# A change to a kernel

A Trainium2 kernel in Tile. Each change is traced through the code before it is run; then its result is given, and at the end why.

## The inputs

From the reference program:

~~~python
D_MODEL = 1024
BATCH = 1
SEQ = 512
DEPTH = 1
N_HEADS_A = 8
HEAD_DIM_A = 64
N_IDX_HEADS = 16
IDX_DIM = 64
TOPK_MAX = 256
N_HEADS_B = 8
QK_NOPE_DIM = 64
QK_ROPE_DIM = 32
V_DIM_B = 64
Q_LORA = 384
KV_LORA = 256
D_MIX = N_HEADS_A * HEAD_DIM_A + N_HEADS_B * V_DIM_B
D_FF = 2816
ROPE_THETA = 10000.0
EPS = 1e-6
Q_BLOCK = 128
PROJ_SIZES = (
    N_HEADS_A * HEAD_DIM_A,
    HEAD_DIM_A,
    HEAD_DIM_A,
    N_IDX_HEADS * IDX_DIM,
    IDX_DIM,
    N_IDX_HEADS,
    Q_LORA,
    KV_LORA,
    QK_ROPE_DIM,
)
D_PROJ = sum(PROJ_SIZES)
CTX_LEN = 256
GRID_W = 64
D_CONV = 1024
CONV_W = 3
N_Q_HEADS = 8
N_KV_HEADS = 2
HEAD_DIM = 128
GROUP = N_Q_HEADS // N_KV_HEADS
N_MOD = 9
Q_W = N_Q_HEADS * HEAD_DIM
KV_W = N_KV_HEADS * HEAD_DIM
PIECE_WIDTHS = (D_CONV, D_CONV, D_CONV, Q_W, KV_W, KV_W, 2 * D_MODEL)
D_IN = int(sum(PIECE_WIDTHS))
SPLITS = tuple(int(s) for s in np.cumsum(PIECE_WIDTHS)[:-1])
_drawn_inputs = setup_inputs
def setup_inputs(seed=0):
    out = dict(first_inputs(seed))
    for name, value in second_inputs(seed + 1).items():
        if name != "x":
            out[name + "_2"] = value
    return out
def setup_inputs(seed=0):
    import zlib
    import numpy as np
    out = dict(_drawn_inputs(seed))
    spreads = {}
    factors = {'g_q_lat': 5.279,
     'g_kv_lat': 3.717,
     'ctx_2': 8.0,
     'c_ctx_2': 3.475,
     'b_mod_2': 2.702,
     'norm1_g_2': 3.57,
     'norm3_g_2': 3.589,
     'q_norm_g_2': 8.0,
     'k_norm_g_2': 8.0}
    for name, (base, spread) in spreads.items():
        noise = np.random.default_rng([zlib.crc32(name.encode()), seed]).standard_normal(out[name].shape)
        drawn = base * np.exp(spread * noise) if base else spread * noise
        out[name] = __import__('jax').numpy.asarray(drawn.astype(out[name].dtype))
    for name, factor in factors.items():
        out[name] = (out[name] * factor).astype(out[name].dtype)
    return out
~~~

## The kernel

This version passes the check below. Parts that the changes do not touch are left out, as marked.

~~~python
import numpy as np
import concourse.bass as bass
import concourse.bacc as bacc
import concourse.tile as tile
from concourse import mybir
from concourse.bass_utils import run_bass_kernel_spmd
F32 = mybir.dt.float32
F32R = mybir.dt.float32r
AF = mybir.ActivationFunctionType
OP = mybir.AluOpType
AX = mybir.AxisListType
PS = bass.MemoryType.PSUM
D = 1024
S = 512
C = 256
KT = 8
FF = 22
EPS = 1e-6
NEG = -1e30
LOW = -3e38
GONE = -3.4e38
THETA = 10000.0
CH = 8
PARTS1 = [11, 11]
PARTS2 = [8, 7, 7]
VEC = {}
_n = 0
for _name, _w in (("g_ffn1", 8), ("g_mix", 8), ("g_ffn2", 8), ("g_final", 8), ("norm1", 8),
                  ("norm2", 8), ("norm3", 8), ("final", 8), ("b_mod", 72), ("conv0", 8),
                  ("conv1", 8), ("conv2", 8), ("q_lat", 3), ("kv_lat", 2), ("qA", 1), ("qB", 1),
                  ("kA", 1), ("kB", 1)):
    VEC[_name] = _n
    _n += _w
NVEC = _n
TABLES = ["ca", "sa", "ck", "sk", "cb", "sb", "cx", "sx"]
def tables():
    def ang(pos, dim_exp):
        inv = (THETA ** (-dim_exp)).astype(np.float32)
        return (pos.astype(np.float32)[None, :] * inv[:, None]).astype(np.float32)
    def cs(a):
        a = a.astype(np.float64)
        return np.cos(a).astype(np.float32), np.sin(a).astype(np.float32)
    pos = np.arange(S)
    a64 = ang(pos, np.arange(0, 64, 2) / 64.0)
    a32 = ang(pos, np.arange(0, 32, 2) / 32.0)
    inv = np.arange(32) / 32.0
    ax = np.concatenate([ang(pos // 64, inv), ang(pos % 64, inv)])
    k = np.concatenate([a64, a64, a32, np.zeros((48, S), np.float32)])
    out = []
    for a in (np.tile(a64, (4, 1)), k, np.tile(a32, (8, 1)), np.tile(ax, (2, 1))):
        out += list(cs(a))
    return np.ascontiguousarray(np.stack(out))
def blocks(w):
    k, f = w.shape
    return w.reshape(k // 128, 128, f // 128, 128).transpose(2, 0, 1, 3)
def pack(i):
    out = []
    n = [0]
    def add(b):
        b = b.reshape(-1, 128, 128)
        out.append(b)
        n[0] += len(b)
    def align(m):
        r = -n[0] % m
        if r:
            add(np.zeros((r, 128, 128), np.float32))
    def cols(w, idx):
        idx = np.asarray(idx)
        g = w[:, np.maximum(idx, 0)]
        if (idx < 0).any():
            g = np.where(idx >= 0, g, np.float32(0))
        return g
    def ffn(gate, up, down, parts, twice=False):
        g, u, d = blocks(gate), blocks(up), blocks(down)
        f0 = 0
        for n, p in enumerate(parts):
            f = f0
            if n == 0:
                for _ in range(2 if twice else 1):
                    add(np.stack([g[0], u[0], g[1], u[1]], 1))
                f = 2
            for f in range(f, f0 + p):
                add(g[f])
                add(u[f])
            for _ in range(2 if twice and n == len(parts) - 1 else 1):
                for m in range(KT):
                    add(d[m, f0:f0 + p])
            f0 += p
        align(CH)
    R = lambda a, m: list(range(a, a + m))
    ffn(i["w1_gate"][0], i["w1_up"][0], i["w1_down"][0], PARTS1)
    w = i["w_in"][0]
    qa, ka, va, qi, ki, wi, cq, ckv, kr = [int(v) for v in np.cumsum([0, 512, 64, 64, 1024, 64, 16, 384, 256])]
    for e in range(2):
        add(blocks(cols(w, R(ki + 32 * e, 32) + R(ka + 32 * e, 32) + R(kr + 16 * e, 16)
                        + ([-1] * 16 if e else R(wi, 16)) + R(va + 32 * e, 32))))
    def pairs(base, m):
        for p in range(m):
            for e in range(2):
                add(blocks(cols(w, sum([R(base + 64 * (4 * p + h) + 32 * e, 32) for h in range(4)], []))))
    pairs(qi, 4)
    add(blocks(w[:, cq:cq + 384]))
    add(blocks(w[:, ckv:ckv + 256]))
    wi_ = i["w_in"][0]
    def qaproj(p, e):
        add(blocks(cols(wi_, sum([R(qa + 64 * (4 * p + h) + 32 * e, 32) for h in range(4)], []))))
    qaproj(0, 0)
    w = i["w_uq"][0]
    for e in range(2):
        add(blocks(cols(w, sum([R(96 * h + 64 + 16 * e, 16) for h in range(8)], []))))
    qaproj(0, 1)
    wkv = i["w_ukv"][0]
    d = blocks(i["w_out"][0])
    def mla(p):
        add(blocks(cols(w, R(96 * 2 * p, 64) + R(96 * (2 * p + 1), 64))))
        add(blocks(cols(wkv, R(128 * 2 * p, 64) + R(128 * (2 * p + 1), 64))))
        if p % 2 == 0:
            align(2)
            add(blocks(cols(wkv, sum([R(128 * (2 * p + h) + 64, 64) for h in range(4)], []))).transpose(1, 0, 2, 3))
    def wout(h, m):
        add(d[m, 4 * h:4 * h + 4])
    for t in ORDER1:
        {"mla": mla, "wout": wout, "qa": qaproj}[t[1]](*t[2:])
    align(CH)
    ffn(i["w2_gate"][0], i["w2_up"][0], i["w2_down"][0], PARTS1)
    w = i["ffn1_w_in_2"][0]
    ffn(w[:, :2816], w[:, 2816:], i["ffn1_w_out_2"][0], PARTS2, True)
    w = i["w_in_2"][0]
    q0, k0, v0, g0 = 3072, 4096, 4352, 4608
    def half(base, e):
        return sum([R(base + 128 * h + 64 * a + 32 * e, 32) for h in range(2) for a in range(2)], [])
    for _ in range(2):
        for e in range(2):
            add(blocks(cols(w, half(k0, e))))
        add(blocks(w[:, v0:v0 + 256]).transpose(1, 0, 2, 3))
    wb = blocks(w)
    for what, m, e in ORDER2:
        if what == "conv":
            add(wb[(8, 16, 0)[e] + m])
        else:
            add(blocks(cols(w, half(q0 + 256 * m, e))))
    bc, ba = blocks(i["w_branch_conv_2"][0]), blocks(i["w_branch_attn_2"][0])
    gt = g0 // 128
    for m in range(KT):
        add(wb[gt + m])
        add(bc[m])
        add(wb[gt + 8 + m])
        add(ba[m])
    add(blocks(i["w_out_2"][0]))
    w = i["ffn2_w_in_2"][0]
    ffn(w[:, :2816], w[:, 2816:], i["ffn2_w_out_2"][0], PARTS1)
    align(CH)
    a = np.concatenate(out)
    return np.ascontiguousarray(a.reshape(-1, CH, 128, 128).transpose(0, 2, 1, 3)).reshape(-1, 128, CH * 128)
ORDER1 = [(-1, "mla", 0), (-1, "qa", 1, 0), (-1, "qa", 1, 1), (0, "mla", 1), (1, "mla", 2), (2, "mla", 3)]
ORDER1 += [(10 + _m, "wout", 1, _m) for _m in range(8)] + [(99, "wout", 0, _m) for _m in range(8)]
ORDER2 = [("q", _p, _e) for _p in range(4) for _e in range(2)] + [("conv", _m, _e) for _m in range(8) for _e in range(3)]
def host(i):
    f = lambda a: np.asarray(a)
    i = {k: f(v) for k, v in i.items()}
    col = lambda a: a.reshape(-1, 128).T
    vec = np.zeros((128, NVEC), np.float32)
    def put(name, a):
        a = np.asarray(a)
        vec[:, VEC[name]:VEC[name] + a.shape[1]] = a
    for name, key in (("g_ffn1", "g_ffn1"), ("g_mix", "g_mix"), ("g_ffn2", "g_ffn2"), ("norm1", "norm1_g_2"),
                      ("norm2", "norm2_g_2"), ("norm3", "norm3_g_2"), ("b_mod", "b_mod_2"),
                      ("q_lat", "g_q_lat"), ("kv_lat", "g_kv_lat")):
        put(name, col(i[key][0]))
    put("g_final", col(i["g_final"]))
    put("final", col(i["final_g_2"]))
    for j in range(3):
        put(f"conv{j}", col(i["conv_w_2"][0, j]))
    for n in "qk":
        g = i[f"{n}_norm_g_2"][0].reshape(2, 2, 32)
        for e, c in ((0, "A"), (1, "B")):
            put(n + c, np.tile(g[:, e].reshape(64), 2)[:, None])
    return {
        "xT": np.ascontiguousarray(i["x"][0].T).reshape(KT, 128, S),
        "ctxT": np.ascontiguousarray(i["ctx_2"][0].T.reshape(4, 2, 128, C).transpose(0, 2, 1, 3)).reshape(4, 128, 2 * C),
        "W": pack(i),
        "wmod": np.ascontiguousarray(i["w_mod_2"][0].T.reshape(72, 128, 2, 512).transpose(0, 2, 1, 3)),
        "cc": np.ascontiguousarray(np.broadcast_to(
            np.stack([i["c_2"][0], i["c_ctx_2"]]).reshape(2, 2, 1, 512), (2, 2, 128, 512))),
        "vec": vec,
        "tab": tables(),
    }
def build(nc, tc, a, o, stop=None):
    from contextlib import ExitStack
    with ExitStack() as es:
        pool = lambda name, bufs, **kw: es.enter_context(tc.tile_pool(name=name, bufs=bufs, **kw))
        P = dict(c=pool("consts", 1), sm=pool("small", 6), w=pool("weights", 3), a=pool("attn", 24),
                 s=pool("slots", 58), p=pool("psum", 8, space=PS),
                 d=pool("dram", 8, space=bass.MemoryType.DRAM))
        with tc.manual_schedule(engines={mybir.EngineType.PE, mybir.EngineType.SP}):
            body(nc, tc, a, o, P, stop)
def body(nc, tc, a, o, P, stop):
    V, A, G, T, Y = nc.vector, nc.scalar, nc.gpsimd, nc.tensor, nc.sync
    cp = P["c"]
    def f32(t):
        return t.bitcast(F32)
    def slot(name, dt=F32):
        return P["s"].tile([128, 512], dt, name=name, tag="s")
    def aslot(name, dt=F32):
        return P["a"].tile([128, 512], dt, name=name, tag="a")
    def psum(name):
        return P["p"].tile([128, 512], F32, name=name, tag="p")
    def small(name, w=1):
        return P["sm"].tile([128, w], F32, name=name)
    st = {"n": 0, "lo": V}
    nch = a["W"].shape[0]
    def dma(dst, src):
        Y.dma_start(dst, src)
    raw, conv_ = {}, {}
    def parts(c):
        n = 2 if c == 0 else 1
        return [slice(i * CH * 128 // n, (i + 1) * CH * 128 // n) for i in range(n)]
    def wload(c):
        if c < nch:
            raw[c] = P["w"].tile([128, CH * 128], F32, name="wraw")
            for r in parts(c):
                dma(raw[c][:, r], a["W"][c][:, r])
    def wsplit(c):
        if c < nch:
            w = raw.pop(c)
            hi = P["w"].tile([128, CH * 128], F32R, name="whi")
            lo = P["w"].tile([128, CH * 128], F32R, name="wlo")
            for r in parts(c):
                A.activation(hi[:, r], w[:, r], AF.Copy)
                st["lo"].tensor_tensor(lo[:, r], w[:, r], f32(hi[:, r]), op=OP.subtract)
            conv_[c] = hi, lo
    def take(n):
        got = []
        for _ in range(n):
            b = st["n"]
            st["n"] += 1
            if b % CH == 0:
                c = b // CH
                conv_.pop(c - 1, None)
                wload(c + 3)
                for i in {0: (0, 1), 1: (2, 3)}.get(c, (c + 2,)):
                    wsplit(i)
            j = b % CH
            got.append(tuple(t[:, 128 * j:128 * j + 128] for t in conv_[b // CH]))
        return got
    def take_wide(n):
        b = st["n"]
        assert b % n == 0 and CH % n == 0
        take(n)
        j = b % CH
        return tuple(t[:, 128 * j:128 * (j + n)] for t in conv_[b // CH])
    def align(n):
        st["n"] += -st["n"] % n
    def mm1(p, w, act, first, last):
        (wh, wl), (h, l) = w, act
        T.matmul(p, wh, h, start=first, stop=False)
        T.matmul(p, wh, l, start=False, stop=False)
        T.matmul(p, wl, h, start=False, stop=last)
    def mm(p, ws, acts):
        n = len(acts)
        for k in range(n):
            mm1(p, ws[k], acts[k], k == 0, k == n - 1)
    def split(src, alloc=slot, lo=None, n=512, name="sp"):
        h = alloc(name + "h", F32R)
        l = alloc(name + "l", F32R)
        A.activation(h[:, :n], src, AF.Copy)
        (lo or V).tensor_tensor(l[:, :n], src, f32(h[:, :n]), op=OP.subtract)
        return h, l
    vec = cp.tile([128, NVEC], F32, name="vec")
    vc = lambda name, k=0: vec[:, VEC[name] + k:VEC[name] + k + 1]
    vcs = lambda name, w=8: vec[:, VEC[name]:VEC[name] + w]
    ones = cp.tile([128, 1], F32, name="ones")
    V.memset(ones, 1.0)
    A.activation(cp.tile([128, 1], F32, name="silu_table"), ones, AF.Silu)
    x = [slot("x")]
    dma(x[0], a["xT"][0])
    dma(vec, a["vec"])
    wload(0)
    def x_load(k):
        if k < KT:
            x.append(slot("x"))
            dma(x[k], a["xT"][k])
    x_load(1)
    wload(1)
    ident = cp.tile([128, 128], F32, name="ident")
    V.memset(ident, 1.0)
    G.affine_select(out=ident, in_=ident, pattern=[[1, 128]], compare_op=OP.is_equal, fill=0.0, base=0,
                    channel_multiplier=-1)
    identr = cp.tile([128, 128], F32R, name="identr")
    V.tensor_copy(identr, ident)
    half2 = cp.tile([128, 2], F32, name="half2")
    V.memset(half2, 0.0)
    for e in range(2):
        V.memset(half2[64 * e:64 * e + 64, e:e + 1], 1.0)
    mhalf = cp.tile([128, 8], F32, name="mhalf")
    G.memset(mhalf, -0.5)
    cmf = cp.tile([128, 128], F32, name="cmf")
    G.memset(cmf, 0.0)
    G.affine_select(out=cmf, in_=cmf, pattern=[[-1, 128]], compare_op=OP.is_ge, fill=NEG, base=0,
                    channel_multiplier=1)
    cmask = cp.tile([128, 128], F32R, name="cmask")
    V.tensor_copy(cmask, cmf)
    def colsum(sq, n, rhs=None):
        rhs = ones if rhs is None else rhs
        w = rhs.shape[-1]
        p = psum("ss")
        for j in range(n // 128):
            T.matmul(p[:, w * j:w * j + w], sq[:, 128 * j:128 * j + 128], rhs, start=True, stop=True)
        return p[:, :w * n // 128]
    def rstd(src, inv, post=None, base=None):
        w = src.shape[-1]
        v = small("var", 8)[:, :w]
        if base is None:
            V.tensor_scalar(v, src, inv, EPS, op0=OP.mult, op1=OP.add)
        else:
            V.scalar_tensor_tensor(v, src, inv, base, op0=OP.mult, op1=OP.add)
        y = small("rstd", 8)[:, :w]
        G.tensor_tensor(y, v, mhalf[:, :w], op=OP.pow)
        if post is not None:
            V.tensor_scalar(y, y, post, None, op0=OP.mult)
        return y
    def bcast(y, n, per=1, name="rb", alloc=slot, first=None):
        p = psum("bc")
        if per > 1:
            w = y.shape[-1]
            wide = alloc("wide")
            V.tensor_copy(wide[:, :n].rearrange("p (c d) -> p c d", c=w), y.unsqueeze(2).to_broadcast([128, w, n // w]))
        for j in range(n // 128):
            l = wide[:, 128 * j:128 * j + 128] if per > 1 else y[:, j:j + 1].to_broadcast([128, 128])
            T.matmul(p[:, 128 * j:128 * j + 128], l, ident, start=True, stop=True)
        if first is not None:
            V.tensor_tensor(first, first, p[:, :n], op=OP.mult)
        rb = alloc(name)
        A.activation(rb[:, :n], p[:, :n], AF.Copy)
        return rb
    pending, fresh = [], []
    def tick():
        for g in list(pending):
            if next(g, "end") == "end":
                pending.remove(g)
        pending.extend(fresh)
        fresh.clear()
    def later(g):
        next(g)
        fresh.append(g)
    def drain(until=lambda: not pending and not fresh):
        while not until():
            tick()
    class Squares:
        def __init__(self):
            self.acc = None
        def add(self, t, scale=None, eng=None, last=False):
            s = slot("sq")[:, :t.shape[-1]]
            if scale is None:
                A.activation(s, t, AF.Square)
            else:
                A.activation(s, t, AF.Square, scale=scale)
            if last:
                self.last = s
            elif self.acc is None:
                self.acc = s
            else:
                (eng or G).tensor_tensor(self.acc, self.acc, s, op=OP.add)
        def early(self, inv=1.0, eps=0.0):
            self.base = small("base", 4)
            V.tensor_scalar(self.base, colsum(self.acc, 512), inv, eps, op0=OP.mult, op1=OP.add)
    def gsplit1(t, gain):
        h = slot("xh", F32R)
        l = slot("xl", F32R)
        A.activation(h, t, AF.Identity, scale=gain)
        V.scalar_tensor_tensor(l, t, gain, f32(h), op0=OP.mult, op1=OP.subtract)
        return h, l
    def silu_mul(pg, pu, rb, n=512):
        s = slot("silu")[:, :n]
        if rb is not None:
            g = slot("gate")[:, :n]
            V.tensor_tensor(g, pg, rb, op=OP.mult)
            A.activation(s, g, AF.Silu)
            V.tensor_tensor(g, pu, rb, op=OP.mult)
            G.tensor_tensor(s, s, g, op=OP.mult)
        else:
            A.activation(s, pg, AF.Silu)
            V.tensor_tensor(s, pu, s, op=OP.mult)
        return s
    wm = {"n": 0}
    macc = {e: cp.tile([128, 2, w], F32, name=f"macc{e}") for e, w in ((0, 72), (1, 40))}
    def mod_side(n):
        cc = {}
        def f():
# ... lines 390 to 395 left out
            for _ in range(n):
# ... lines 397 to 401 left out
                dma(t, a["wmod"][c, h])
                for e in range(2 if c < 40 else 1):
                    j = slot("junk")
                    V.scalar_tensor_tensor(j, t, 1.0, cc[e, h], op0=OP.mult, op1=OP.mult,
                                           accum_out=macc[e][:, h, c:c + 1])
        return f
    def mod_end():
        out = []
        for e, w in ((0, 72), (1, 40)):
            m = cp.tile([128, w], F32, name=f"mod{e}")
            V.tensor_tensor(m, macc[e][:, 0, :], macc[e][:, 1, :], op=OP.add)
            V.tensor_tensor(m, m, vcs("b_mod", w), op=OP.add)
            out.append(m)
        return out
    def ffn(acts, rb, parts, down, side=None, post=None):
        for n, p in enumerate(parts):
            hs = []
            def emit(pg, pu):
                hs.append(split(silu_mul(pg, pu, rb), alloc=aslot if len(hs) < 11 else slot, lo=G, name="ff"))
                if side:
                    side()
            f0 = 0
            if n == 0:
                ps = [psum("pk") for _ in range(4)]
                for k in range(KT):
                    act = acts(k) if callable(acts) else acts[k]
                    ws = take(4)
                    for q in range(4):
# ... lines 430 to 437 left out
            for f in range(f0, p):
                pg, pu = psum("pg"), psum("pu")
                mm(pg, take(8), acts)
                if n == 0 and f == f0:
                    if rb is not None:
                        rb = rb.bc()
                    emit(*ps[:2])
                mm(pu, take(8), acts)
                if n == 0 and f == f0:
                    emit(*ps[2:])
                emit(pg, pu)
            for m in range(KT):
                pd = psum("pd")
                mm(pd, take(p), hs)
                down(m, pd)
                if post and n == len(parts) - 1:
                    post(m)
                if side:
# ... lines 456 to 458 left out
        def __init__(self, f):
            self.f, self.got = f, []
        def __call__(self, k):
            return self.f(k)
    class Rms:
        def __init__(self, sq, n=512, inv=1.0 / D, post=None, alloc=slot):
            self.sq, self.n, self.inv, self.post, self.alloc = sq, n, inv, post, alloc
        def ss(self):
            self.y = rstd(colsum(self.sq.acc, self.n), self.inv, self.post)
        def bc(self):
            return bcast(self.y, self.n, alloc=self.alloc)[:, :self.n]
    def finish(ts):
        for k in range(KT):
            dma(o[k], ts[k])
    def down_half(m, pd):
        V.scalar_tensor_tensor(x[m], pd, 0.5, x[m], op0=OP.mult, op1=OP.add)
    class Next:
        def __init__(self, gain, keep=None):
            self.gain, self.acts, self.sq, self.keep = gain, [], Squares(), keep
        def __call__(self, m):
            self.acts.append(gsplit1(x[m], vc(self.gain, m)))
            self.sq.add(x[m], eng=V if m == KT - 1 else G)
            self.rms = Rms(self.sq)
            if self.keep is not None:
                dma(self.keep[m], x[m])
    def start_k(k):
        r = gsplit1(x[k], vc("g_ffn1", k))
        x_load(k + 2)
        if k == 0:
            wload(2)
        sq0.add(x[k])
        return r
    sq0 = Squares()
    dx1 = P["d"].tile([KT, 128, 512], F32, name="dx1", tag="dx")
# ... lines 493 to 499 left out
    def table(name):
        if name not in tab:
            t = slot("t" + name)
            dma(t, a["tab"][TABLES.index(name)])
            tab[name] = t
        return tab[name]
    def project(tiles, acts, name="pj"):
        tick()
        p = psum(name)
        mm(p, take(tiles), acts)
        return p
    def rope(pA, pB, c, s, eng=None):
        eng = eng or G
        t = [aslot("rp") for _ in range(4)]
        V.tensor_tensor(t[0], pA, c, op=OP.mult)
        V.tensor_tensor(t[1], pB, s, op=OP.mult)
        eng.tensor_tensor(t[0], t[0], t[1], op=OP.subtract)
        V.tensor_tensor(t[2], pA, s, op=OP.mult)
        V.tensor_tensor(t[3], pB, c, op=OP.mult)
        eng.tensor_tensor(t[2], t[2], t[3], op=OP.add)
        return t[0], t[2]
    def rsplit(ab, n=512, lo=G):
        return [split(t, alloc=aslot, n=n, lo=lo, name="rs") for t in ab]
    def spill(ab, n=512):
        d = P["d"].tile([4, 128, n], F32, name="spill", tag=f"d{n}")
        for r in range(2):
            for e in range(2):
                dma(d[2 * e + r], f32(ab[r][e][:, :n]))
        return d
# ... lines 529 to 537 left out
    def kstack(r0):
        h = slot("ksh", F32R)
        l = slot("ksl", F32R)
        for r in range(2):
            dma(f32(h[64 * r:64 * r + 64]), dk[0][0:2, r0:r0 + 32, :])
        dma(f32(l[:64]), dk[0][2:4, r0:r0 + 32, :])
        return h, l
    ki, ka = [], []
    krs = slot("krs", F32R)
    def k_side():
        r = rsplit(rope(*pk, ckr, skr, V), lo=V)
        yield
        dk.append(spill(r))
        yield
        ki.extend(kstack(0))
        ka.extend(kstack(32))
        for r, c in enumerate((0, 2, 0)):
            dma(f32(krs[32 * r:32 * r + 32]), dk[0][c:c + 2, 64:80, :])
    vah = slot("vah", F32R).rearrange("p (j e d) -> p j e d", j=4, e=2)
    val = slot("val", F32R).rearrange("p (j e d) -> p j e d", j=4, e=2)
    wi = cp.tile([128, 4, 16], F32, name="wi")
# ... lines 559 to 575 left out
    def stacks(d, hs):
        out = []
        for h in hs:
            t = slot("qs", F32R)
            dma(f32(t), d[:, 32 * h:32 * h + 32, :])
            out.append(t)
        return out
    def stack_logits(p, q, k, j, last=True):
        n = 128 * (j + 1)
        T.matmul(p[:, :n], q[:, 128 * j:128 * j + 128], k[0][:, :n], start=True, stop=False)
        T.matmul(p[:, :n], q[:64, 128 * j:128 * j + 128], k[1][:64, :n], start=False, stop=last)
# ... lines 587 to 595 left out
    def index(pr, hs):
        drain(lambda: pr in qst)
        for h in hs:
            for j in range(1, 4):
                n = 128 * (j + 1)
                p = psum("pi")
                stack_logits(p, qst[pr][h], ki, j)
                r = aslot("relu")
                A.activation(r[:, :n], p[:, :n], AF.Relu)
                V.scalar_tensor_tensor(score[j][:, :n], r[:, :n], wi[:, j, 4 * pr + h:4 * pr + h + 1],
                                       score[j][:, :n], op0=OP.mult, op1=OP.add)
    def q_side(key, ab, store=qst, wait=1):
        r = rsplit(ab, lo=V)
        yield
        d = spill(r)
        for _ in range(wait):
            yield
        store[key] = stacks(d, range(4))
# ... lines 614 to 618 left out
    for pr in range(1, 4):
        p = [project(8, acts)]
        if pr > 2:
            index(*heads.pop(0))
        p.append(project(8, acts))
        later(q_side(pr, rope(*p, car, sar, V)))
        if pr > 1:
            index(*heads.pop(0))
    def latent_raw(n, idx):
        raw, sq = [], Squares()
        for i in range(n):
            p = project(8, acts)
            t = slot("lat")
            V.tensor_tensor(t, p, rb, op=OP.mult)
            sq.add(t)
            raw.append(t)
            for _ in range(idx.pop(0) if idx else 0):
                index(*heads.pop(0))
        return raw, sq
    class Latent:
        def __init__(self, raw, sq, gain, inv, post=None):
            self.raw, self.gain = raw, gain
            self.rms = Rms(sq, 512, inv, post)
        def acts(self):
            r = self.rms.bc()
            out = []
            for m, t in enumerate(self.raw):
                V.scalar_tensor_tensor(t, t, vc(self.gain, m), r, op0=OP.mult, op1=OP.mult)
                out.append(split(t, lo=G, name="lt"))
            return out
    def topk():
        for r in range(16):
            for j in range(1, 4):
                n = 128 * (j + 1)
                m8 = P["sm"].tile([128, 8], F32, name="m8")
                V.max(m8, score[j][:, :n])
                V.match_replace(out=score[j][:, :n], in_to_replace=m8, in_values=score[j][:, :n],
                                imm_value=GONE)
                yield
    lq = Latent(*latent_raw(3, [1, 2, 2]), "q_lat", 1.0 / 384, 96.0 ** -0.5)
    raw0, sq0 = latent_raw(1, [])
    lq.rms.ss()
    lkv = project(8, acts)
    raw0.append(slot("lat"))
    V.tensor_tensor(raw0[1], lkv, rb, op=OP.mult)
    sq0.add(raw0[1])
    lkv = Latent(raw0, sq0, "kv_lat", 1.0 / 256)
    for t in (car, sar):
        V.tensor_scalar(t, t, 0.125, None, op0=OP.mult)
    qas, qap = {}, []
    def qa_proj(pr, e):
        qap.append(project(8, acts))
        if e:
            later(q_side(pr, rope(*qap, car, sar), qas, 5))
            qap.clear()
    qn = lq.acts()
    tcb, tsb = table("cb"), table("sb")
    qa_proj(0, 0)
    lkv.rms.ss()
    p = project(3, qn), project(3, qn)
    dpe = []
    def pe_side():
        r = rsplit(rope(*p, tcb, tsb, V), lo=V)
        yield
        dpe.append(spill(r))
        yield
    later(pe_side())
    kvn = lkv.acts()
    qa_proj(0, 1)
    PC = (slice(0, 128), slice(0, 256), slice(128, 512), slice(0, 512))
    PT = (0, 1, 0, 2)
    def soft(qk, mask):
        pt = [psum("pS") for _ in range(3)]
        Pt = [aslot("P") for _ in range(3)]
        ps = [pt[PT[j]][:, PC[j]] for j in range(4)]
        Ps = [Pt[PT[j]][:, PC[j]] for j in range(4)]
        ssum = small("ssum", 4)
        nm = small("nm", 4)
        for js in ((0, 2), (1,), (3,)):
            for j in js:
                qk(ps[j], j)
                mask(ps[j], j)
            for j in js:
                V.tensor_reduce(nm[:, j:j + 1], ps[j], axis=AX.X, op=OP.max, negate=True)
                A.activation(Ps[j], ps[j], AF.Exp, bias=nm[:, j:j + 1], accum_out=ssum[:, j:j + 1])
        def norm():
            ri = small("ri", 4)
            V.reciprocal(ri, ssum)
            for j in range(4):
                G.tensor_scalar(Ps[j], Ps[j], ri[:, j:j + 1], 1.0, op0=OP.mult, op1=OP.mult)
        return Ps, norm
    def trans(Ps):
        out = {}
        for kbs in ((0,), (1, 3), (2,)):
            pt = psum("pT")
            w = 0
            where = {}
            for kb in kbs:
                where[kb] = slice(w, w + 512 - 128 * kb)
                for j in range(kb, 4):
                    T.transpose(pt[:, w:w + 128], Ps[j][:, 128 * kb:128 * kb + 128], ident)
                    w += 128
            th = aslot("Th", F32R)
            tl = aslot("Tl", F32R)
            A.activation(th[:, :w], pt[:, :w], AF.Copy)
            V.tensor_tensor(tl[:, :w], pt[:, :w], f32(th[:, :w]), op=OP.subtract)
            for kb in kbs:
                out[kb] = th[:, where[kb]], tl[:, where[kb]]
        return out
    def pv(tr, vpad):
        po = psum("pO")
        for kb in (0, 1, 3, 2):
            vh, vl = vpad(kb)
            q0 = 128 * kb
            h, l = tr[kb]
            T.matmul(po[:, q0:], vh, h, start=kb == 0, stop=False, skip_group_check=True)
            T.matmul(po[:, q0:], vl, h, start=False, stop=False, skip_group_check=True)
            T.matmul(po[:, q0:], vh, l, start=False, stop=kb == 2, skip_group_check=True)
        return po
    def dmask(p, j):
        T.matmul(p, identr, masks[j][:, :128 * (j + 1)] if j else cmask, start=False, stop=True)
    def mmask(p, j):
        T.matmul(p[:, 128 * j:128 * j + 128], identr, cmask, start=False, stop=True)
    outs, mouts = [], []
    def out_half(lst, e, po):
        if e == 0:
            lst.append((slot("oh", F32R), slot("ol", F32R)))
        h, l = lst[-1]
        r = slice(64 * e, 64 * e + 64)
        A.activation(h[r], po[r], AF.Copy)
        V.tensor_tensor(l[r], po[r], f32(h[r]), op=OP.subtract)
    def dsa(h):
        drain(lambda: h // 4 in qas)
        q = qas[h // 4][h % 4]
        Ps, norm = soft(lambda p, j: stack_logits(p, q, ka, j, last=False), dmask)
        def rest(tr):
            out_half(outs, h % 2, pv(tr, lambda kb: tuple(t[:, kb].rearrange("p e d -> p (e d)")
                                                          for t in (vah, val))))
        return norm, lambda: trans(Ps), rest
    mp = {}
    def mla_proj(pr):
        pq = project(3, qn)
        pk = project(2, kvn)
        qnope = split(pq, name="qn")
        knope = split(pk, name="kn")
        if pr % 2 == 0:
            align(2)
            ws = [take_wide(2), take_wide(2)]
            vs = []
            for b in range(2):
                pw = psum("pv")
                for i in range(2):
                    t0, c = 256 * b + 128 * i, slice(256 * i, 256 * i + 256)
                    for k in range(2):
                        h, l = (t[:, t0:t0 + 128] for t in kvn[k])
                        wh, wl = ws[k]
                        T.matmul(pw[:, c], h, wh, start=k == 0, stop=False)
                        T.matmul(pw[:, c], l, wh, start=False, stop=False)
                        T.matmul(pw[:, c], h, wl, start=False, stop=k == 1)
                vs.append(split(pw, name="v"))
            mp["v"] = vs
        v = [[t[:, 256 * (kb % 2) + 128 * (pr % 2):256 * (kb % 2) + 128 * (pr % 2) + 128]
              for t in mp["v"][kb // 2]] for kb in range(4)]
        mp[pr] = qnope, knope, v
        if dpe:
            qpe_load(pr)
    qpes = {}
    def qpe_load(pr):
        if pr in qpes:
            return
        qpes[pr] = []
        for e in range(2):
            t = slot("qpe", F32R)
            hh = 16 * (2 * pr + e)
            for r, c in enumerate((0, 0, 2)):
                dma(f32(t[32 * r:32 * r + 32]), dpe[0][c:c + 2, hh:hh + 16, :])
            qpes[pr].append(t)
    def mla(hd):
        (qh, ql), (kh, kl), v = mp[hd // 2]
        drain(lambda: dpe)
        qpe_load(hd // 2)
        qpe = qpes[hd // 2]
        e = hd % 2
        r = slice(64 * e, 64 * e + 64)
        def qk(p, j):
            n = 128 * (j + 1)
            c = slice(128 * j, 128 * j + 128)
            T.matmul(p, qh[r, c], kh[r, :n], start=True, stop=False)
            T.matmul(p, ql[r, c], kh[r, :n], start=False, stop=False)
            T.matmul(p, qh[r, c], kl[r, :n], start=False, stop=False)
            T.matmul(p, qpe[e][:96, c], krs[:96, :n], start=False, stop=False)
        Ps, norm = soft(qk, mmask)
        def rest(tr):
            out_half(mouts, e, pv(tr, lambda kb: v[kb]))
        return norm, lambda: trans(Ps), rest
    nx = Next("g_ffn2")
    def wout(h, m):
        if h == 1:
            x[m] = slot("x")
            dma(x[m], dx1[m])
        pd = psum("pd")
        mm(pd, take(4), (outs, mouts)[h])
        V.tensor_tensor(x[m], pd, x[m], op=OP.add)
        if h == 0:
            nx(m)
    order = list(ORDER1)
    def fill(i):
        while order and order[0][0] <= i:
            t = order.pop(0)
            {"mla": mla_proj, "wout": wout, "qa": qa_proj}[t[1]](*t[2:])
    fill(-1)
    trs, rests, prev = {}, {}, None
    for i in range(18):
        if i == 8:
            for _ in topk():
                pass
            masks = {}
            for j in range(1, 4):
                n = 128 * (j + 1)
                masks[j] = slot("mask", F32R)
                V.tensor_scalar(masks[j][:, :n], score[j][:, :n], -3.3e38, NEG, op0=OP.is_gt, op1=OP.mult)
        if i < 16:
            norm, tf, rests[i] = mla(i) if i < 8 else dsa(i - 8)
            norm()
        fill(i)
        if i > 0 and prev:
            trs[i - 1] = prev()
        prev = tf if i < 16 else None
        if i > 1:
            rests.pop(i - 2)(trs.pop(i - 2))
        if i == 5:
            st["lo"] = V
    fill(99)
    align(CH)
    if stop == 2:
        return finish(x)
    st["lo"] = V
    md = {}
    def derive():
        ml, mc = mod_end()
        def gain(name, m, i, nm, base=None):
            t = cp.tile([128, 8], F32, name=nm)
            V.scalar_tensor_tensor(t, m[:, 8 * i:8 * i + 8], 1.0, vcs(name), op0=OP.add, op1=OP.mult)
            if base:
                V.tensor_tensor(t, t, vcs(base), op=OP.mult)
            return t
        def halved(m, i, nm):
            t = cp.tile([128, 8], F32, name=nm)
            V.tensor_scalar(t, m[:, 8 * i:8 * i + 8], 0.5, None, op0=OP.mult)
            return t
        md.update(ml=ml, mc=mc, g1c=gain("norm1", mc, 1, "g1c"), g1x=gain("norm1", ml, 1, "g1x", "g_final"),
                  g2c=gain("norm2", mc, 4, "g2c"), g2x=gain("norm2", ml, 4, "g2x"),
                  g3x=gain("norm3", ml, 7, "g3x"), h2x=halved(ml, 2, "h2x"), h2c=halved(mc, 2, "h2c"),
                  h8x=halved(ml, 8, "h8x"))
    col = lambda name, k: md[name][:, k:k + 1]
    mls = lambda i: (lambda k: md["ml"][:, 8 * i + k:8 * i + k + 1])
    mcs = lambda i: (lambda k: md["mc"][:, 8 * i + k:8 * i + k + 1])
    cx = []
    cxt = lambda k: cx[k // 2][:, 256 * (k % 2):256 * (k % 2) + 256]
    def shifted(t, shift, h, l):
        A.activation(h, t, AF.Identity, bias=shift)
        V.scalar_tensor_tensor(l, t, shift, f32(h), op0=OP.add, op1=OP.subtract)
    class Ctx:
        def __init__(self, gain, shift):
            self.gain, self.shift, self.sq = gain, shift, None
        def square(self, t):
            if self.sq is None:
                self.sq = Squares()
            self.sq.add(t, eng=V)
        def squares(self):
            sq = self.sq
            s = slot("sq")[:, :256]
            V.tensor_tensor(s, sq.acc[:, :256], sq.acc[:, 256:], op=OP.add)
            sq.acc = s
            self.rms = Rms(sq, 256)
        def acts(self):
            r = self.rms.bc()
            out = []
            for k in range(KT):
                if k % 2 == 0:
                    H, L, t = slot("ch", F32R), slot("cl", F32R), slot("ct")
                c = slice(256 * (k % 2), 256 * (k % 2) + 256)
                V.scalar_tensor_tensor(t[:, c], cxt(k), col(self.gain, k), r, op0=OP.mult, op1=OP.mult)
                shifted(t[:, c], self.shift(k), H[:, c], L[:, c])
                out.append((H[:, c], L[:, c]))
            return out
    class Mod:
        def __init__(self, gain, shift, final=False):
            self.gain, self.shift, self.final = gain, shift, final
            self.xg, self.sq, self.sq1 = [], Squares(), Squares()
        def __call__(self, m):
            e = V if m > KT - 3 else G
            self.sq.add(x[m], eng=e, last=m == KT - 1)
            if self.final:
                self.sq1.add(x[m], scale=vc("g_final", m), eng=e, last=m == KT - 1)
            t = slot("xg")
            A.activation(t, x[m], AF.Identity, scale=col(self.gain, m))
            self.xg.append(t)
        def ss(self):
            self.sq.early(1.0 / D, EPS)
            if self.final:
                self.sq1.early()
            y = rstd(colsum(self.sq.last, 512), 1.0 / D, base=self.sq.base)
            if self.final:
                self.y0 = y
                t = small("t4", 4)
                s1 = small("s1", 4)
                V.tensor_tensor(s1, colsum(self.sq1.last, 512), self.sq1.base, op=OP.add)
                V.tensor_tensor(t, y, y, op=OP.mult)
                V.tensor_tensor(t, t, s1, op=OP.mult)
                y1 = rstd(t, 1.0 / D)
                y = small("y01", 4)
                V.tensor_tensor(y, self.y0, y1, op=OP.mult)
            self.y = y
        def bc(self):
            self.r = bcast(self.y, 512, first=self.xg[0])
        def act(self, k, even=()):
            t = self.xg[k]
            if k:
                (V if k in even else G).tensor_tensor(t, t, self.r, op=OP.mult)
            h, l = slot("xh", F32R), slot("xl", F32R)
            shifted(t, self.shift(k), h, l)
            return h, l
    nm = Mod("g1x", mls(0), final=True)
    def post(m):
        if m == 0:
            mod_side(200)()
            derive()
            for k in range(4):
                t = slot("cx")
                dma(t, a["ctxT"][k])
                cx.append(t)
            c1 = md["c1"] = Ctx("g1c", mcs(0))
        nm(m)
        c1 = md["c1"]
        if m == 2:
            for t in cx:
                c1.square(t)
            c1.squares()
        if m == 4:
            c1.rms.ss()
        if m == 5:
            md["ca"] = c1.acts()
    ffn(nx.acts, nx.rms, PARTS1, down_half, mod_side(3), post)
    if stop == 3:
        return finish(x)
    ca = md["ca"]
    nm2 = Mod("g2x", mls(3))
    for n, p in enumerate(PARTS2):
        hs, hc = [], []
        def emit_c(pg, pu):
            sc = silu_mul(pg, pu, None, 256)
            f = len(hc)
            if f % 2 == 0:
                emit_c.t = slot("fch", F32R), slot("fcl", F32R)
            H, L = (t[:, 256 * (f % 2):256 * (f % 2) + 256] for t in emit_c.t)
            A.activation(H, sc, AF.Copy)
            G.tensor_tensor(L, sc, f32(H), op=OP.subtract)
            hc.append((H, L))
        def emit_x(pg, pu):
            hs.append(split(silu_mul(pg, pu, None), alloc=aslot, lo=G, name="ff"))
        f0 = 0
        if n == 0:
            ps = [psum("pc")[:, :256] for _ in range(4)]
            for k in range(KT):
                ws = take(4)
                for q in range(4):
                    mm1(ps[q], ws[q], ca[k], k == 0, k == KT - 1)
                if k == 2:
                    nm.ss()
                if k == 5:
                    nm.bc()
                    xa = [nm.act(0)]
            pcs = ps
            ps = [psum("pk") for _ in range(4)]
            for k in range(KT):
                if k:
                    xa.append(nm.act(k))
                ws = take(4)
                for q in range(4):
                    mm1(ps[q], ws[q], xa[k], k == 0, k == KT - 1)
                if k in (1, 3):
                    emit_c(*pcs[k - 1:k + 1])
            emit_x(*ps[:2])
            emit_x(*ps[2:])
            rb0 = bcast(nm.y0, 512)
            for k in range(KT):
                V.scalar_tensor_tensor(x[k], x[k], vc("g_final", k), rb0, op0=OP.mult, op1=OP.mult)
            f0 = 2
        for f in range(f0, p):
            ws = take(16)
            pc = psum("pc")
            mm(pc[:, :256], ws[:8], ca)
            mm(pc[:, 256:], ws[8:], ca)
            emit_c(pc[:, :256], pc[:, 256:])
            pg, pu = psum("pg"), psum("pu")
            mm(pg, ws[:8], xa)
            mm(pu, ws[8:], xa)
            emit_x(pg, pu)
        last = n == len(PARTS2) - 1
        def down_c(m, ws):
            pc = psum("pc")
            mm(pc[:, :256], ws, hc)
            V.scalar_tensor_tensor(cxt(m), pc[:, :256], col("h2c", m), cxt(m), op0=OP.mult, op1=OP.add)
        if last:
            c2 = Ctx("g2c", mcs(3))
            for m in range(KT):
                down_c(m, take(p))
                if m % 2:
                    c2.square(cx[m // 2])
            c2.squares()
        for m in range(KT):
            ws = take(p)
            pd = psum("pd")
            mm(pd, ws, hs)
            V.scalar_tensor_tensor(x[m], pd, col("h2x", m), x[m], op0=OP.mult, op1=OP.add)
            if last:
# ... lines 1036 to 1038 left out
                if m == 3:
                    ca = c2.acts()
            else:
                down_c(m, ws)
    align(CH)
# ... lines 1044 to 1047 left out
    def assemble(ab, e, dst, n, c0=0):
        for i in range(2):
            for r in range(2):
                dma(f32(dst[i][64 * r:64 * r + 64, c0:c0 + n]), f32(ab[r][i][64 * e:64 * e + 64, :n]))
# ... lines 1052 to 1075 left out
    def heads_out(name, lst):
        def done(ab):
            for e in range(2):
                t = slot(name + "h", F32R), slot(name + "l", F32R)
                assemble(ab, e, t, 512)
                lst.append(t)
        return done
    kc = slot("kch", F32R), slot("kcl", F32R)
    def kc_out(ab):
        for e in range(2):
            assemble(ab, e, kc, 256, 256 * e)
    vt = {}
    def values(b, src, ws):
        p = psum("pv")
        for i in range(2):
            c = slice(256 * i, 256 * i + 256)
            j = i if b == 0 else 2 * (b - 1) + i
            for k in range(KT):
                h, l = (t[:, 128 * j:128 * j + 128] for t in src[k])
                wh, wl = ws[k]
                T.matmul(p[:, c], h, wh, start=k == 0, stop=False)
                T.matmul(p[:, c], l, wh, start=False, stop=False)
                T.matmul(p[:, c], h, wl, start=False, stop=k == KT - 1)
        vt[b] = split(p, name="vt")
# ... lines 1100 to 1106 left out
    dx = P["d"].tile([KT, 128, 512], F32, name="dx2", tag="dx")
# ... lines 1108 to 1118 left out
    def vblk(kb, kv):
        c = slice(256 * (kb % 2) + 128 * kv, 256 * (kb % 2) + 128 * kv + 128)
        return tuple(t[:, c] for t in vt[kb // 2])
    oh = []
    class Head:
        def __init__(self, q, kv):
            self.q, self.kv = q, kv
            self.P0, self.P1 = [], []
            self.sums = small("sums", 8)
        def logits(self, j2):
# ... lines 1129 to 1144 left out
            for e in range(2):
# ... lines 1146 to 1151 left out
                self.P1.append(P1t[:, cb])
        def norm(self, j2):
            c = slice(2 * j2, 2 * j2 + 2)
            ri = small("ri2", 2)
            V.tensor_tensor(ri, self.sums[:, c], self.sums[:, 4 + 2 * j2:6 + 2 * j2], op=OP.add)
            V.reciprocal(ri, ri)
            for e in range(2):
                for t in (self.P1[2 * j2 + e], self.P0[2 * j2 + e]):
                    G.tensor_scalar(t, t, ri[:, e:e + 1], 1.0, op0=OP.mult, op1=OP.mult)
        def trans(self, kb):
            pt = psum("pT")
            for j in range(4):
                src = self.P1[j][:, 128 * kb:128 * kb + 128] if kb < 2 else self.P0[j][:, 128 * (kb - 2):128 * (kb - 1)]
                T.transpose(pt[:, 128 * j:128 * j + 128], src, ident)
            return split(pt, alloc=aslot, name="T")
        def pv(self, po, tr, kb):
            vh, vl = vblk(kb, self.kv)
            th, tl = tr
            T.matmul(po, vh, th, start=kb == 0, stop=False)
            T.matmul(po, vl, th, start=False, stop=False)
            T.matmul(po, vh, tl, start=False, stop=kb == 5)
    qt, qp = [], []
    def qproj(m, e):
        qp.append(project(8, xa))
        if e:
            later(headnorm(*qp, vc("qA"), vc("qB"), 512, 128.0 ** -0.5, (cX, sX), heads_out("q", qt)))
            qp.clear()
    yc, cvp = [], []
    def conv(m, part):
# ... lines 1181 to 1191 left out
        if part == 2:
            y = cvp[0]
            V.tensor_tensor(y, cvp[2], y, op=OP.mult)
            yc.append(split(y, alloc=slot if m < 6 else aslot, lo=G, name="yc"))
            cvp.clear()
    order = list(ORDER2)
    def nxt():
        if order:
            t = order.pop(0)
            (conv if t[0] == "conv" else qproj)(*t[1:])
    for _ in range(11):
        nxt()
    prev = None
    for h in range(9):
        drain(lambda: len(qt) > min(h, 7))
        cur = Head(qt[h], h // 4) if h < 8 else None
        tr = {}
        if prev:
            po = psum("pO")
            tr[0], tr[1] = prev.trans(0), prev.trans(1)
        if cur:
            cur.logits(0)
        nxt()
        if prev:
            prev.pv(po, tr[0], 0)
            prev.pv(po, tr[1], 1)
            tr[2], tr[3] = prev.trans(2), prev.trans(3)
        if cur:
            cur.norm(0)
            cur.logits(1)
        else:
            nxt()
        if prev:
            prev.pv(po, tr[2], 2)
            prev.pv(po, tr[3], 3)
            tr[4], tr[5] = prev.trans(4), prev.trans(5)
        if cur:
            cur.norm(1)
        nxt()
        if prev:
            prev.pv(po, tr[4], 4)
            prev.pv(po, tr[5], 5)
            oh.append(split(po, name="o"))
        prev = cur
    while order:
        nxt()
# ... lines 1238 to 1259 left out
    def down8(m, pd):
        V.scalar_tensor_tensor(x[m], pd, col("h8x", m), x[m], op0=OP.mult, op1=OP.add)
    fin = {}
    def post8(m):
        if not fin:
            fin["sq"], fin["x"] = Squares(), []
        fin["sq"].add(x[m], eng=V if m > KT - 3 else G, last=m == KT - 1)
        t = slot("xf")
        A.activation(t, x[m], AF.Identity, scale=vc("final", m))
        fin["x"].append(t)
# ... lines 1270 to 1274 left out
    for k in range(KT):
        t = fin["x"][k]
        (G if k % 3 == 2 else V).tensor_tensor(t, t, r, op=OP.mult)
        dma(o[k], t)
    assert st["n"] == a["W"].shape[0] * CH, (st["n"], a["W"].shape)
def kernel(**inputs):
    nc = bacc.Bacc("TRN2", target_bir_lowering=False, num_devices=1)
    arrays = {"in_" + k: v for k, v in host(inputs).items()}
    a = {k[3:]: nc.dram_tensor(k, v.shape, mybir.dt.from_np(v.dtype), kind="ExternalInput").ap()
         for k, v in arrays.items()}
    o = nc.dram_tensor("out", (KT, 128, S), F32, kind="ExternalOutput").ap()
    with tile.TileContext(nc, schedule_with_timeline_sim=True) as tc:
        build(nc, tc, a, o)
    r = run_bass_kernel_spmd(nc, [arrays], core_ids=[0])
    y = np.asarray(r.results[0]["out"]).reshape(D, S)
    return np.ascontiguousarray(y.T)[None]
~~~

## The check

Each version is built for the chip and then run in the instruction-level simulator with its race detector on. The run must end, and the outputs must be finite and agree with the reference within bounds. A version can fail by a data race, a semaphore race, a deadlock, NaN or inf, wrong values, a read of memory that it has not written, or a refusal by the build. The simulator fills memory that was never written with NaN and refuses most reads of bytes that still belong to an earlier tile. Tile gives a tile its slot at its first write; tiles of one tag take their slots in the order in which the code first writes them, while other ready work may be reordered; a deadlock over slots is found when the kernel is built.

## Change 1, to the kernel above

~~~diff
--- before.py
+++ after.py
@@ -827,7 +827,7 @@
             t = order.pop(0)
             {"mla": mla_proj, "wout": wout, "qa": qa_proj}[t[1]](*t[2:])
     fill(-1)
-    trs, rests, prev = {}, {}, None
+    tfs, trs, rests = {}, {}, {}
     for i in range(18):
         if i == 8:
             for _ in topk():
@@ -838,14 +838,14 @@
                 masks[j] = slot("mask", F32R)
                 V.tensor_scalar(masks[j][:, :n], score[j][:, :n], -3.3e38, NEG, op0=OP.is_gt, op1=OP.mult)
         if i < 16:
-            norm, tf, rests[i] = mla(i) if i < 8 else dsa(i - 8)
+            norm, tfs[i], rests[i] = mla(i) if i < 8 else dsa(i - 8)
             norm()
         fill(i)
-        if i > 0 and prev:
-            trs[i - 1] = prev()
-        prev = tf if i < 16 else None
-        if i > 1:
-            rests.pop(i - 2)(trs.pop(i - 2))
+        for q in (i - 2,) if i < 16 else (i - 2, i - 1) if i == 16 else (i - 1,):
+            if q in tfs:
+                trs[q] = tfs.pop(q)()
+            if q - 1 in trs:
+                rests.pop(q - 1)(trs.pop(q - 1))
         if i == 5:
             st["lo"] = V
     fill(99)
~~~

### Trace

1. The diff, hunk by hunk.
 - Hunk 1: `trs, rests, prev = {}, {}, None` becomes `tfs, trs, rests = {}, {}, {}`. Only Python state changes.
 - Hunk 2a: `norm, tfs[i], rests[i] = ...` files the transpose closure under its head number instead of in `tf`.
 - Hunk 2b: the tail of each trip now loops over `q`. It moves the call of `trans` (tag "a" tiles `Th`, `Tl`; PSUM `pT`) and of `rest` (PSUM `pO`; tag "s" tiles `oh`, `ol` in `outs` and `mouts`). `fill(i)` stays where it was, before this tail.

2. Hunk 1 and 2a: does every name exist when it is read? `tfs` is filled for i = 0..15, `trs[q]` only from `tfs.pop(q)()`, and `rests[q-1]` only when `q - 1 in trs`. `rests[i]` is set in the same statement as `tfs[i]`. `prev` and `tf` are not read again in this loop, and `prev = None` is set anew before the later head loop. No name is missing.

3. The trips by hand, old against new.
 - Old: trip i ran trans(i-1), then rest(i-2).
 - New, i = 0: q = -2, nothing. i = 1: q = -1, nothing. i = 2: q = 0, trans(0), and -1 is not in `trs`. i = 3: trans(1), rest(0).
 - Middle, i = 9: q = 7, trans(7), rest(6). i = 10: q = 8, trans(8), rest(7).
 - End, i = 15: trans(13), rest(12). i = 16: q = 14 gives trans(14), rest(13); q = 15 gives trans(15), rest(14). i = 17: q = 16 is not in `tfs`, 15 is in `trs`, so rest(15).
 - All sixteen transposes and all sixteen rests run, each once and in head order. What has moved is that rest(h) now comes in trip h+3 where it came in trip h+2, up to head 13; heads 14 and 15 keep or regain their trips.

4. Does the extra trip of delay exhaust tag "a" (24 slots)? `soft` takes three `P` tiles, `trans` takes three `Th` and three `Tl`. During trip i at trans(i-2) these are live: P(i), P(i-1), P(i-2), which is 9; T(i-2), 6; T(i-3), 6, since rest(i-3) comes after. That totals 21, against 18 before.
 Other users in the stretch are `rope` and `rsplit` tiles of the head-group-1 `q_side`, made in `fill(-1)`. The rsplit leaves four "rs" tiles until their spill. `mla_proj` calls `project` twice and each call ticks. In `fill(0)` the first tick moves this generator to `pending` and the second runs `d = spill(r)`. At that time only P(0) is live, so the sum is small. In the steady trips 21 fit in 24, as far as the printed lines show.

5. At i = 16, two transposes run in one trip. At trans(15): rest(13) has released T(13), T(14) holds 6, T(15) takes 6, and P(15) holds 3. That is 15. PSUM tag "p" has 8 slots: `pT` is read by the `th`/`tl` pair straight after its transposes, and `pO` by `out_half` in the same rest. Neither is held over to another trip.

6. Small tiles: `norm()` is still called right after `soft`, so `ssum`, `nm` and `ri` live no longer than before. The moved closures hold only `Ps`, which tag "a" covers, and `v` or `vah`/`val`. For mla the `v` views sit in `mp["v"]`'s tiles, tag "s", held one trip longer; the pv of heads 0 to 3 now end at trip 6 and of 4 to 7 at trip 10. Tag "s" has 58 slots, and its total cannot be formed from the printed lines. Weight order: `rest` and `trans` call no `take`, so the packed stream is consumed in the same order.

7. Who reads what `rest` writes, and when? `rest` of an mla head runs `out_half(mouts, e, ...)`. For e = 0 it appends a fresh pair `(slot("oh", F32R), slot("ol", F32R))` and writes rows 0..63; for e = 1 it writes `r = slice(64 * e, 64 * e + 64)`, rows 64..127 of the same pair. So `mouts[3]` is whole only after rest(7).
 The reader is `wout(1, m)`: `mm(pd, take(4), (outs, mouts)[h])`. Its trips come from `ORDER1 += [(10 + _m, "wout", 1, _m) ...]`, and `fill` pops an entry when `order[0][0] <= i`. So wout(1, 0) is issued by `fill(10)`.

8. Is rest(7) issued before `fill(10)`? In the old code rest(7) came at the end of trip 9, just ahead of `fill(10)`: the 10 in `ORDER1` was fitted to that. In the new code trip 9 ends with rest(6), by step 3, and rest(7) comes in trip 10 after the line `fill(i)`.
 At `fill(10)` the list holds four pairs, because rest(6) has e = 0 and appended the fourth. Therefore `n = len(acts)` is 4, no index fails, and the Python runs through. But `mouts[3]` has only rows 0..63 written.

9. What the machine does with it. `mm1(p, ws[3], acts[3], ...)` issues three matmuls whose moving operand is `h` or `l`, a full `[128, 512]` tile, with all 128 partitions contracted. Rows 64..127 of both tiles have no earlier write in the code, so no write-to-read wait can be made for them. The later `A.activation(h[r], po[r], AF.Copy)` of head 7 can only be ordered after this read.
 PE order is manual, so the pv matmuls of rest(7), which produce `po`, stand behind wout(1, 0) on PE. Rows 64..127 therefore cannot be right on any schedule. The Trainium skill's TensorE page says matmuls start and complete in program order, which leaves no way for the later pv to come first.
 The bytes read are either an earlier tile's, in a tag of 58 reused slots, or never written. Both are a refused or NaN read; the contraction spans all rows, so NaN would enter all of `pd` and then x[0].

10. Slots apart, wout(1, 0) waits on the `mouts` pairs up to rows 0..63 from rest(6), on weights, and on `x[0]` from `dx1`; none of these needs rest(7). Head 7's out copy waits on wout(1, 0), which is ahead of it. No cycle is visible.

11. The other consumers: wout(1, 1) in `fill(11)` follows rest(7) in trip 10, so m = 1..7 see whole tiles. wout(0, m) is in `fill(99)` after rest(15) in trip 17. Masks are made at i == 8 before dsa(0). Only wout(1, 0) is hit.

12. Weighing: the slot sums appear to hold and no name is missing. The one fault is certain on every schedule: the first output projection of the mla half reads rows 64..127 of `mouts[3]` before head 7 writes them. The forecast is a failure by a read of memory not written for that tile; NaN in x[0] would be the consequence if the bytes were never written and the read were let through.

Verdict before the run: it reads memory that it has not written, or goes out of bounds (chance of passing: 3 in 100).

### Result

The version read memory that it had not written, or went out of bounds.

~~~text
RuntimeError: Attempt to read data for sbuf tensor oh_5398 (id: 1051) accessed memory that's potentially conflicting with
  - sq_3682 (line 203, 
~~~

## Trying a fix

Steps 7 to 9 found it. The message, cut after "line 203", names `oh_5398`, a tile from `out_half`, over bytes of the earlier `sq_3682`: rows 64..127 of `mouts[3]`, read by `wout(1, 0)`. The `10` in `ORDER1` must follow the delayed `rest(7)`, since undoing the delay would undo the change.

~~~diff
--- before.py
+++ after.py
@@ -154,5 +154,5 @@
     return np.ascontiguousarray(a.reshape(-1, CH, 128, 128).transpose(0, 2, 1, 3)).reshape(-1, 128, CH * 128)
 ORDER1 = [(-1, "mla", 0), (-1, "qa", 1, 0), (-1, "qa", 1, 1), (0, "mla", 1), (1, "mla", 2), (2, "mla", 3)]
-ORDER1 += [(10 + _m, "wout", 1, _m) for _m in range(8)] + [(99, "wout", 0, _m) for _m in range(8)]
+ORDER1 += [(11 + _m, "wout", 1, _m) for _m in range(8)] + [(99, "wout", 0, _m) for _m in range(8)]
 ORDER2 = [("q", _p, _e) for _p in range(4) for _e in range(2)] + [("conv", _m, _e) for _m in range(8) for _e in range(3)]
 def host(i):
~~~

`rest(7)` ends trip 10, so `fill(11)` reads eight fully written tiles. Entries 11 to 17 run in the loop and the eighth, 18, opens `fill(99)`, ahead of every `wout(0, m)`; `pack` sees the same order. The `mouts` tiles live slightly longer, while each `x[m]` is allocated a trip later. Tag "a" stays at 21 of 24. The remaining risk is the uncounted total of tag "s", which favours a pass. Chance of passing: 87 in 100.

The patched version passed the check.

The run confirms that `wout(1, 0)` at `fill(11)`, after rest(7) in trip 10, passes; the patched version was not run on a chip. The patch cures the fault and keeps the whole delay of change 1. It gives up `wout(1, 0)` in trip 10 and moves `wout(1, 7)` behind the loop. Calling `fill(i)` after the tail of each trip would also order them, which no run tested. The pass shows no deadlock over tag "s", but not its total.

## Why change 1 failed

The deciding rule is the check's refusal of a read of bytes that still belong to an earlier tile; that head 7's rows are unwritten at that point follows from the code. Before the change, rest(7) ended trip 9, ahead of `fill(10)`, and that order alone protected the read. A chip would add products of stale rows into x[0], since the pv matmuls of head 7 stand behind `wout(1, 0)` on PE and matmuls complete in program order by the Trainium skill's TensorE page.

The trace in hindsight. The forecast was right, by the real cause. Steps 7 and 8 decided it, and both hold. Recounted: rest(7) falls in trip 9 in the old loop and trip 10 in the new; tag "a" holds 9 + 6 + 6 = 21 against 18; trans(15) stands at 6 + 6 + 3 = 15. The result settles what step 9 left open, stale or never written: the bytes were an earlier tile's. Step 6 left the tag "s" total open and step 4 was limited to the printed lines. The message comes from the run, and a deadlock over slots is found at the build, so neither tag deadlocked, and step 10 is borne out; the totals themselves are not shown. The trace named no second fault, and the patched version, which changes only the trip numbers in `ORDER1`, passed.

To carry over. When a change delays the call that completes a tile in parts, recompute the trip of its last part and compare it with every trip number written elsewhere as a constant, such as the 10 in `ORDER1`, including which comes first within a trip.
